# A change to a kernel

A Trainium2 kernel in Tile for eight cores. Each change is traced through the code before it is run; then its result is given, and at the end why.

## The inputs

From the reference program:

~~~python
D_MODEL = 1024
BATCH = 1
SEQ = 256
DEPTH = 1
CHUNK = 64
MIX_W = D_MODEL
POOL_W = MIX_W // 2
CONV_W = MIX_W - POOL_W
POOL_WINDOWS = (2, 4, 8, 16)
N_POOL_GROUPS = len(POOL_WINDOWS)
POOL_GROUP_W = POOL_W // N_POOL_GROUPS
N_CONV_GROUPS = 4
CONV_K = 3
IN_PROJ_W = POOL_W + 3 * CONV_W
MEM_LEN = 256
N_XHEADS = 4
XHEAD_DIM = D_MODEL // N_XHEADS
N_EXPERTS = 32
TOP_K = 4
D_FF = D_MODEL
SWIGLU_LIMIT = 7.0
SWIGLU_ALPHA = 1.702
EXPERT_BLOCK = 256
RMS_EPS = 1e-5
kernel_name = "hybrid_pool_conv_xattn_moe_encoder"
_drawn_inputs = setup_float32
def setup_float32(seed: int = 0) -> dict:
    key = jax.random.key(0)
    ks = jax.random.split(key, 24)
    f32 = jnp.float32
    nrm = lambda k, shape, scale: jax.random.normal(k, shape, f32) * scale
    gain = lambda k, shape: 1.0 + 0.05 * jax.random.normal(k, shape, f32)
    L = DEPTH
    return {
        "x": jax.random.normal(ks[0], (BATCH, SEQ, D_MODEL), f32),
        "mem": jax.random.normal(ks[1], (BATCH, MEM_LEN, D_MODEL), f32),
        "g_mix": gain(ks[2], (L, D_MODEL)),
        "w_in": nrm(ks[3], (L, D_MODEL, IN_PROJ_W), D_MODEL ** -0.5),
        "w_pool": nrm(ks[4], (L, N_POOL_GROUPS, POOL_GROUP_W, POOL_GROUP_W), POOL_GROUP_W ** -0.5),
        "pool_scale": 1.0 + 0.1 * jax.random.normal(ks[5], (L, POOL_W), f32),
        "conv_w": nrm(ks[6], (L, CONV_K, CONV_W), CONV_K ** -0.5),
        "w_out": nrm(ks[7], (L, MIX_W, D_MODEL), MIX_W ** -0.5),
        "g_xattn": gain(ks[8], (L, D_MODEL)),
        "g_mem": gain(ks[9], (L, D_MODEL)),
        "w_q": nrm(ks[10], (L, D_MODEL, D_MODEL), D_MODEL ** -0.5),
        "w_k": nrm(ks[11], (L, D_MODEL, D_MODEL), D_MODEL ** -0.5),
        "w_v": nrm(ks[12], (L, D_MODEL, D_MODEL), D_MODEL ** -0.5),
        "w_o": nrm(ks[13], (L, D_MODEL, D_MODEL), D_MODEL ** -0.5),
        "g_moe": gain(ks[14], (L, D_MODEL)),
        "w_router": nrm(ks[15], (L, D_MODEL, N_EXPERTS), D_MODEL ** -0.5),
        "b_router": nrm(ks[16], (L, N_EXPERTS), 0.01),
        "w_gate_up": nrm(ks[17], (L, N_EXPERTS, D_MODEL, 2 * D_FF), D_MODEL ** -0.5),
        "b_gate_up": nrm(ks[18], (L, N_EXPERTS, 2 * D_FF), 0.01),
        "w_down": nrm(ks[19], (L, N_EXPERTS, D_FF, D_MODEL), D_FF ** -0.5),
        "b_down": nrm(ks[20], (L, N_EXPERTS, D_MODEL), 0.01),
        "g_final": gain(ks[21], (D_MODEL,)),
    }
def setup_float32(seed=0):
    import zlib
    import numpy as np
    out = dict(_drawn_inputs(seed))
    spreads = {}
    factors = {'g_xattn': 3.219,
     'g_mem': 4.112,
     'b_gate_up': 35.745,
     'b_down': 40.721,
     'g_moe': 2.812,
     'b_router': 7.214}
    for name, (base, spread) in spreads.items():
        noise = np.random.default_rng([zlib.crc32(name.encode()), seed]).standard_normal(out[name].shape)
        drawn = base * np.exp(spread * noise) if base else spread * noise
        out[name] = __import__('jax').numpy.asarray(drawn.astype(out[name].dtype))
    for name, factor in factors.items():
        out[name] = (out[name] * factor).astype(out[name].dtype)
    return out
def setup_inputs():
    return {k: jnp.asarray(v).astype(jnp.bfloat16) for k, v in setup_float32(0).items()}
~~~

## The kernel

This version passes the check below. Parts that the changes do not touch are left out, as marked.

~~~python
import concourse.bass as bass
import concourse.tile as tile
from concourse import mybir
BF = mybir.dt.bfloat16
F16 = mybir.dt.float16
F32 = mybir.dt.float32
I32 = mybir.dt.int32
ALU = mybir.AluOpType
ACTF = mybir.ActivationFunctionType
AX = mybir.AxisListType
ET = mybir.EngineType
EPS = 1e-5
CAP = 64
OV = CAP
DEPTH = 4
RING = 28
A8 = ("core_a", "core_b", "hbm")
A4 = ("core_a", "core_b")
def input_shard_spec():
    return {
        "w_pool": (None, A4, "hbm", None),
        "pool_scale": (None, A4),
# ... lines 23 to 31 left out
def kernel(tc, ins, outs):
    nc = tc.nc
    out = outs[0]
    PE, DVE, ACT, POOL, SP = nc.tensor, nc.vector, nc.scalar, nc.gpsimd, nc.sync
    pid_sp = SP.partition_id()
    pid_v = DVE.partition_id()
    groups = [list(range(8))]
    def bc(ap, dim, n):
        a = ap.unsqueeze(dim)
        shape = list(a.shape)
        shape[dim] = n
        return a.broadcast_to(shape)
# ... lines 44 to 49 left out
    ):
        def big(shape=(128, 512), dt=F32, name="big"):
            return ps.tile(list(shape), dt, name=name, tag="big", bufs=2)
        def res(shape=(128, 512), dt=F32, name="res"):
            return ps.tile(list(shape), dt, name=name, tag="res", bufs=2)
        def misc(shape=(128, 512), dt=F32, name="misc"):
            return ps.tile(list(shape), dt, name=name, tag="misc", bufs=2)
        def gu(shape=(128, 512), dt=F32, name="gu"):
            return ps.tile(list(shape), dt, name=name, tag="gu", bufs=2)
        def slot():
            return ring.tile([128, 2048], BF, name="w")
        rowi = kp.tile([128, 256], F32, name="rowi")
        coli = kp.tile([128, 1], F32, name="coli")
        pi = kp.tile([128, 1], I32, name="pi")
        veca = kp.tile([32, 128], BF, name="veca")
        vecb = kp.tile([64, 128], BF, name="vecb")
        wtab = kp.tile([128, 8], F32, name="wtab")
        negh = kp.tile([128, 2], F32, name="negh")
# ... lines 68 to 70 left out
        for tt in range(2):
# ... lines 72 to 87 left out
        wpl = kp.tile([128, 128], BF, name="wpl")
        POOL.dma_start(out=wpl[0:64, :], in_=ins["w_pool"][0, 0])
        POOL.dma_start(out=wpl[64:128, :], in_=ins["w_pool"][0, 0])
        POOL.dma_start(out=vecb[16:24, :], in_=ins["g_mem"][0].rearrange("(r c) -> r c", c=128))
        POOL.dma_start(out=vecb[24:32, :], in_=ins["g_moe"][0].rearrange("(r c) -> r c", c=128))
# ... lines 93 to 96 left out
        mem = slot()[:].rearrange("p (a d) -> p a d", a=2)
        for tt in range(2):
# ... lines 99 to 107 left out
        gxa = kp.tile([128, 1024], BF, name="gxa")
        grow = kp.tile([1, 1024], BF, name="grow")
        SP.dma_start(out=grow[:], in_=ins["g_xattn"][0:1, :])
        wr = kp.tile([128, 8, 32], BF, name="wr")
        POOL.dma_start(out=wr[:], in_=ins["w_router"][0].rearrange("(k p) n -> p k n", p=128))
        brt = kp.tile([32, 32], BF, name="brt")
        POOL.dma_start(out=brt[:], in_=bc(ins["b_router"][0, :], 0, 32))
        bgu = kp.tile([128, 2048], BF, name="bgu")
        res_r = kp.tile([96, 1024], BF, name="res_r")
        res_l = kp.tile([96, 32], BF, name="res_l")
        gfin = kp.tile([32, 1024], BF, name="gfin")
        POOL.dma_start(out=res_r[64:96, :], in_=ins["b_down"][0])
        POOL.dma_start(out=gfin[:], in_=bc(ins["g_final"][:], 0, 32))
        T1 = kp.tile([128, 8, 2, 256], BF, name="T1")
        T2 = kp.tile([128, 8, 2, 256], BF, name="T2")
        pb_ = kp.tile([128, 4096], BF, name="partb")
        rb_ = kp.tile([128, 4096], BF, name="recvb")
        ab_ = kp.tile([128, 2112], BF, name="gathb")
# ... lines 126 to 131 left out
        recv5 = [rb_[:, h * 1024:(h + 1) * 1024].rearrange("p (a d) -> p a d", a=2) for h in range(2)]
        hn3a = ab_[:, 0:2112].rearrange("p (a d) -> p a d", a=2)
        fin = rb_[:, 2048:4096].rearrange("p (a d) -> p a d", a=2)
        recv6 = rb_[:, 0:2048].rearrange("p (a d) -> p a d", a=2)
        fin2 = ab_[:, 0:2048].rearrange("p (a d) -> p a d", a=2)
        hn2r = kp.tile([128, 2048], BF, name="hn2r")
        outs_ = hn2r[0:32, 0:1024]
        hn3s = hn2r[0:32, 0:1056]
        ident = kp.tile([128, 128], BF, name="ident")
        identf = kp.tile([128, 128], F32, name="identf")
        identh = kp.tile([128, 128], F16, name="identh")
        band = kp.tile([128, 2, 256], BF, name="band")
        inv = kp.tile([128, 256], F32, name="inv")
        pidf = kp.tile([128, 1], F32, name="pidf")
        winf = kp.tile([128, 1], F32, name="winf")
        gTa = kp.tile([128, 32], F32, name="gTa")
        gT = kp.tile([128, 64], F32, name="gT")
        sel = kp.tile([128, 2, 128], BF, name="sel")
        selx = kp.tile([128, 2, 128], BF, name="selx")
        sel3 = kp.tile([128, 128], BF, name="sel3")
        tri = kp.tile([128, 128], BF, name="tri")
        ones = kp.tile([128, 128], BF, name="ones")
        onef = kp.tile([128, 128], F32, name="onef")
        esel = kp.tile([128, 4, CAP], BF, name="esel")
        wrf = kp.tile([128, 8, 32], F32, name="wrf")
        brf = kp.tile([32, 32], F32, name="brf")
        zero = kp.tile([128, 32], BF, name="zero")
        DVE.memset(zero[:], 0.0)
        DVE.memset(ones[:], 1.0)
        DVE.memset(negh[:], -0.5)
        DVE.tensor_scalar(ident[:], rowi[:, 0:128], coli[:, 0:1], None, ALU.is_equal)
        DVE.tensor_copy(identf[:], ident[:])
        DVE.tensor_copy(pidf[:], rowi[:, bass.ds(pid_v, 1)])
        DVE.tensor_copy(winf[:], wtab[:, bass.ds(pid_v, 1)])
        cnt = wk.tile([128, 256], F32, name="cnt", tag="kb", bufs=10)
        DVE.tensor_scalar(cnt[:, 0:128], rowi[:, 0:128], 1.0, winf[:, 0:1], ALU.add, ALU.min)
        dd = wk.tile([128, 256], F32, name="dd", tag="kb", bufs=10)
        m2 = wk.tile([128, 256], F32, name="m2", tag="kb", bufs=10)
        DVE.tensor_scalar(dd[:, 0:144], rowi[:, 0:144], coli[:, 0:1], None, ALU.subtract)
        DVE.tensor_scalar(m2[:, 0:144], dd[:, 0:144], 0.0, None, ALU.is_ge)
        DVE.scalar_tensor_tensor(m2[:, 0:144], dd[:, 0:144], winf[:, 0:1], m2[:, 0:144], ALU.is_lt, ALU.mult)
        m1 = wk.tile([128, 128], F32, name="m1", tag="kb", bufs=10)
        DVE.memset(band[:, 0, 144:256], 0.0)
        DVE.tensor_copy(band[:, 0, 128:144], m2[:, 128:144])
        def row_square(src, ss, tt):
            jk = wk.tile([128, 1024], BF, name="jk")
            ACT.activation(jk[:], src[:, tt, :], ACTF.Square, accum_out=ss[:, tt:tt + 1])
        def rows_finish(ss, name):
            ms = wk.tile([128, 2], F32, name=name + "_ms")
            POOL.tensor_scalar(ms[:], ss[:], 1.0 / 1024, EPS, ALU.mult, ALU.add)
            r = wk.tile([128, 2], F32, name=name + "_r")
            POOL.tensor_tensor(r[:], ms[:], negh[:], ALU.pow)
            return r
        def raw_transpose(src):
            pts = [(big, misc)[h % 2]((128, 2, 256), BF, name="pt") for h in range(4)]
            for kt in range(8):
                for tt in range(2):
                    PE.transpose(pts[kt % 4][:, kt // 4, tt * 128:(tt + 1) * 128], src[:, tt, kt * 128:(kt + 1) * 128], ident[:])
            return pts
        def gained(pts, gain, dst, between=None):
            for kt in range(8):
                p = pts[kt % 4][:, kt // 4, :]
                g = gain[:, kt:kt + 1]
                ACT.activation(dst[:, kt, 0, :], p, ACTF.Copy, scale=g)
                DVE.scalar_tensor_tensor(dst[:, kt, 1, :], p, g, dst[:, kt, 0, :], ALU.mult, ALU.subtract)
                if kt == 3 and between is not None:
                    between()
        def warm(n, f=misc, into=None):
            src = T1[:, 7:8, :, :].rearrange("p a h t -> p (a h t)")
            if into is None:
                pw = f(name="pwarm")
                for _ in range(n):
                    PE.matmul(pw[:], ident[:], src, start=True, stop=True)
            else:
                for _ in range(n):
                    PE.matmul(into, zero[:], src, start=False, stop=False, skip_group_check=True)
        DVE.scalar_tensor_tensor(m1[:], dd[:, 0:128], 0.0, cnt[:, 0:128], ALU.is_equal, ALU.mult)
        DVE.tensor_tensor(band[:, 0, 0:128], m2[:, 0:128], m1[:], ALU.subtract)
        pva = gu((128, 32), BF, name="pva")
        PE.transpose(pva[:], veca[:], ident[0:32, 0:32])
        DVE.tensor_copy(gTa[:], pva[:])
        xpt = raw_transpose(x)
        xss = wk.tile([128, 2], F32, name="x_ss")
        row_square(x, xss, 0)
        DVE.scalar_tensor_tensor(band[:, 1, 128:256], dd[:, 0:128], 0.0, winf[:, 0:1].broadcast_to([128, 128]), ALU.is_equal, ALU.mult)
        DVE.tensor_tensor(band[:, 1, 128:256], m2[:, 0:128], band[:, 1, 128:256], ALU.subtract)
        DVE.reciprocal(inv[:, 0:16], cnt[:, 0:16])
        DVE.tensor_scalar(inv[:, 16:256], rowi[:, 16:256], 0.0, inv[:, 15:16], ALU.mult, ALU.add)
        gained(xpt, gTa, T1[:], between=lambda: row_square(x, xss, 1))
        rx = rows_finish(xss, "x")
        pin = [gu((128, 256), name="pin") for _ in range(2)]
        for kt in range(8):
            for hl in range(2):
                for tt in range(2):
                    PE.matmul(pin[tt][:], T1[:, kt, hl, tt * 128:(tt + 1) * 128], wi[:, kt, :],
                              start=kt == 0 and hl == 0, stop=kt == 7 and hl == 1)
        pvb = misc((128, 64), BF, name="pvb")
        PE.transpose(pvb[:], vecb[:], ident[0:64, 0:64])
        DVE.tensor_copy(gT[:], pvb[:])
        DVE.tensor_scalar(gT[:, 24:32], gT[:, 24:32], 32.0, None, ALU.mult)
        POOL.tensor_copy(woc[64:128, :], woc[0:64, :])
        uu = wk.tile([128, 2, 2, 64], BF, name="u")
        zg = wk.tile([128, 2, 128], F32, name="zg", tag="kb", bufs=10)
        gcs = wk.tile([128, 2, 64], F32, name="gcs")
        for tt in range(2):
            r = rx[:, tt:tt + 1]
            ACT.activation(uu[:, tt, 0, :], pin[tt][:, 0:64], ACTF.Copy, scale=r)
            DVE.scalar_tensor_tensor(uu[:, tt, 1, :], pin[tt][:, 0:64], r, uu[:, tt, 0, :], ALU.mult, ALU.subtract)
        for tt in range(2):
            r = rx[:, tt:tt + 1]
            ACT.activation(gcs[:, tt, :], pin[tt][:, 128:192], ACTF.Copy, scale=r)
            ACT.activation(zg[:, tt, 64:128], pin[tt][:, 64:128], ACTF.Copy, scale=r)
            DVE.scalar_tensor_tensor(zg[:, tt, 0:64], pin[tt][:, 192:256], r, gcs[:, tt, :], ALU.mult, ALU.mult)
        warm(8)
        pd = misc((64, 256), name="pd")
        for hl in range(2):
            PE.matmul(pd[:], uu[:, 0, hl, :], band[:, 0, :], start=hl == 0, stop=False)
        for hl in range(2):
            PE.matmul(pd[:, 128:256], uu[:, 1, hl, :], band[:, 1, 128:256], start=False, stop=hl == 1)
        pz = big((128, 256), name="pz")
        for tt in range(2):
            PE.transpose(pz[:, tt * 128:(tt + 1) * 128], zg[:, tt, :], identf[:])
        d2 = wk.tile([128, 256], BF, name="d2")
        ACT.copy(d2[0:64, :], pd[:])
        DVE.tensor_tensor(d2[64:128, :], pd[:], d2[0:64, :], ALU.subtract)
        pp = misc((128, 256), name="pp")
        PE.matmul(pp[:], wpl[:], d2[:], start=True, stop=True)
        warm(4, gu)
        zc = wk.tile([64, 256], F32, name="zc", tag="kb", bufs=10)
        ACT.activation(zc[:], pz[0:64, :], ACTF.Copy, scale=gT[0:64, 35:36])
        gbT = wk.tile([64, 256], F32, name="gbT", tag="kb", bufs=10)
        ACT.copy(gbT[:], pz[64:128, :])
        ypf = wk.tile([128, 256], F32, name="ypf", tag="kb", bufs=10)
        yp = wk.tile([128, 2, 256], BF, name="yp", tag="kb", bufs=10)
        DVE.scalar_tensor_tensor(ypf[:], pp[:], gT[:, 32:33], inv[:], ALU.mult, ALU.mult)
        ACT.copy(yp[:, 0, :], ypf[:])
        DVE.scalar_tensor_tensor(zc[:, 1:256], pz[0:64, 0:255], gT[0:64, 34:35], zc[:, 1:256], ALU.mult, ALU.add)
        DVE.scalar_tensor_tensor(zc[:, 2:256], pz[0:64, 0:254], gT[0:64, 33:34], zc[:, 2:256], ALU.mult, ALU.add)
        DVE.tensor_tensor(yp[:, 1, :], ypf[:], yp[:, 0, :], ALU.subtract)
        DVE.tensor_tensor(zc[:], zc[:], gbT[:], ALU.mult)
        yc = wk.tile([128, 256], BF, name="yc")
# ... lines 273 to 275 left out
        for tt in range(2):
            ts_ = slice(tt * 128, (tt + 1) * 128)
            for h in range(2):
                pb = (big, gu)[tt](name="pb")
                hs = slice(h * 512, (h + 1) * 512)
                PE.matmul(pb[:], yp[:, 0, ts_], wop[:, hs], start=True, stop=False)
                PE.matmul(pb[:], yp[:, 1, ts_], wop[:, hs], start=False, stop=False)
                pbs.append((pb, ts_, hs))
        for pb, ts_, hs in pbs:
            PE.matmul(pb[:], yc[:, ts_], woc[:, hs], start=False, stop=True)
        for i, (pb, ts_, hs) in enumerate(pbs):
            tt, h = i // 2, i % 2
            hi = part1[:, tt, h * 512:(h + 1) * 512]
            lo = part1[:, tt, 1024 + h * 512:1024 + (h + 1) * 512]
            ACT.copy(hi, pb[:])
            DVE.tensor_tensor(lo, pb[:], hi, ALU.subtract)
        p16 = wk.tile([128, 2], I32, name="p16")
        pm16 = wk.tile([128, 2], F32, name="pm16")
        pxo = wk.tile([128, 1], F32, name="pxo")
        DVE.tensor_single_scalar(p16[:, 0:1], pi[:], 15, ALU.bitwise_and)
        DVE.tensor_single_scalar(p16[:, 1:2], pi[:], 31, ALU.bitwise_and)
        DVE.tensor_copy(pm16[:], p16[:])
        DVE.scalar_tensor_tensor(pxo[:], pidf[:], -16.0, coli[:], ALU.mult, ALU.add)
        row16 = rowi[:, 0:16]
        for m in (sel, selx):
            DVE.memset(m[:], 0.0)
        for t in range(2):
            for m, c in ((selx, pxo[:, 0:1]), (sel, pm16[:, 0:1])):
                o = m[:, t, :].rearrange("p (g a t) -> p g a t", a=2, t=16)[:, :, t, :]
                DVE.tensor_scalar(o, bc(row16, 1, 4), c, None, ALU.is_equal)
        DVE.tensor_scalar(sel3[:].rearrange("p (g t) -> p g t", t=32), bc(rowi[:, 0:32], 1, 4), pm16[:, 1:2], None, ALU.is_equal)
        for h in range(2):
            pgx = misc(name="pgx")
            PE.matmul(pgx[:], ones[0:1, :], grow[:, h * 512:(h + 1) * 512], start=True, stop=True)
            DVE.tensor_scalar(gxa[:, h * 512:(h + 1) * 512], pgx[:], 32.0, None, ALU.mult)
        DVE.tensor_copy(identh[:], ident[:])
        hist = []
        def load_chunk(e, i):
            t = slot()
            for a in range(2):
                if i < 8:
                    src = ins["w_gate_up"][0, e, i * 128:(i + 1) * 128, a * 1024:(a + 1) * 1024]
                elif e < 3:
                    src = ins["w_down"][0, e, (i - 8) * 256 + a * 128:(i - 8) * 256 + (a + 1) * 128, :]
                else:
                    dh, r = (i - 8) // 2, ((i - 8) % 2) * 512 + a * 256
                    src = ins["w_down"][0, e, r:r + 256, dh * 512:(dh + 1) * 512].rearrange("(k p) d -> p k d", p=128)
                o = t[:, a * 1024:(a + 1) * 1024]
                if e == 3 and i >= 8:
                    o = o.rearrange("p (k d) -> p k d", k=2)
                d = SP.dma_start(out=o, in_=src)
                if len(hist) >= DEPTH:
                    tc.add_manual_dep(d.ins, hist[-DEPTH].ins.name,
                                      mybir.DependencyInfo(mybir.DependencyClass.Sync, mybir.DependencyReason.DATA),
                                      reason="load depth")
                hist.append(d)
            return t
        A2A = "R (S t) a d -> S (R t) a d"
        AG = "R (a t) d -> S (R t) a d"
        with tc.collective(replica_groups=groups, sems=9, shared_outs=[rb_[:], ab_[:]]) as cc:
            s1, s2, s3, s4, s5, s6, s7, s8, s9 = cc.sems
            def a2a(dst, src, sem, pat=A2A, buf=None):
                n = cc.remote_dma_broadcast_einops(dst, src, remote_sem=sem, rearrange=pat, sizes={"t": 16})
                cc.wait_inc(sem, n, acquire=[(rb_ if buf is None else buf)[:]])
            def ag(dst, src, sem):
                n = cc.remote_dma_broadcast_einops(dst, src, remote_sem=sem, repeat=AG, sizes={"t": 16})
                cc.wait_inc(sem, n, acquire=[dst])
            a2a(recv1, part1, s1)
            POOL.memset(onef[:], 1.0)
            mpt = raw_transpose(mem)
            mss = wk.tile([128, 2], F32, name="m_ss")
            pr = [res(name="pr") for _ in range(2)]
            for h in range(2):
                for tt in range(2):
                    PE.matmul(pr[h][:], selx[:, tt, :], x[:, tt, h * 512:(h + 1) * 512], start=tt == 0, stop=False,
                              skip_group_check=True)
            gained(mpt, gT[:, 16:24], T2[:])
            kT = kp.tile([128, 2, 2, 256], BF, name="kT")
            vv = kp.tile([128, 2, 256], F16, name="vv")
            pks = [gu((128, 256), name="pk") for _ in range(2)]
            pvs = [big((128, 256), name="pvv") for _ in range(2)]
            for i in range(4):
                kt, hl = i // 2, i % 2
                for dt_ in range(2):
                    PE.matmul(pks[dt_][:], wkk[:, kt, dt_ * 128:(dt_ + 1) * 128], T2[:, kt, hl, :], start=i == 0, stop=False)
            row_square(mem, mss, 0)
            row_square(mem, mss, 1)
            rm = rows_finish(mss, "m")
            def rows_square(pr, n, name):
                ss = [wk.tile([128, 1], F32, name=name + "_ss%d" % h) for h in range(2)]
                for h in range(2):
                    jk = wk.tile([128, 512], BF, name="jkq", tag="kb", bufs=10)
                    ACT.activation(jk[0:n, :], pr[h][0:n, :], ACTF.Square, accum_out=ss[h][0:n, :])
                ms = wk.tile([128, 1], F32, name=name + "_ms")
                DVE.tensor_scalar(ms[0:n, :], ss[0][0:n, :], ss[1][0:n, 0:1], 1024 * EPS, ALU.add, ALU.add)
                r = wk.tile([128, 1], F32, name=name + "_r")
                POOL.tensor_tensor(r[0:n, :], ms[0:n, :], negh[0:n, 0:1], ALU.pow)
                return r
            for h in range(2):
                for i in range(4):
                    tt, hl = i // 2, i % 2
                    c = hl * 1024 + h * 512
                    PE.matmul(pr[h][:], sel[:, tt, :], recv1[:, tt, c:c + 512], start=False, stop=i == 3,
                              skip_group_check=True)
            dgs = []
            for tt in range(2):
                dg = wk.tile([128, 128], F32, name="dg", bufs=2)
                DVE.tensor_scalar(dg[:], identf[:], rm[:, tt:tt + 1], None, ALU.mult)
                dgs.append(dg)
            for i in range(4, 16):
                kt, hl = i // 2, i % 2
                for dt_ in range(2):
                    PE.matmul(pks[dt_][:], wkk[:, kt, dt_ * 128:(dt_ + 1) * 128], T2[:, kt, hl, :], start=False, stop=i == 15)
            prb = misc((128, 256), name="prb")
            for tt in range(2):
                PE.matmul(prb[:, tt * 128:(tt + 1) * 128], onef[:], dgs[tt][:], start=True, stop=True)
# ... lines 392 to 396 left out
            hgt = wk.tile([128, 2, 512], F32, name="hg")
# ... lines 398 to 406 left out
            rmb = wk.tile([128, 256], F32, name="rmb", tag="kb", bufs=10)
            DVE.tensor_copy(rmb[:], prb[:])
            kfs = []
            for dt_ in range(2):
                kf = wk.tile([128, 256], F32, name="kf", tag="kb", bufs=10)
# ... lines 412 to 419 left out
            qT = kp.tile([128, 2, 2, 128], BF, name="qT")
# ... lines 421 to 443 left out
            nm = wk.tile([128, 1], F32, name="nm")
            sm = wk.tile([128, 1], F32, name="sm")
            rs = wk.tile([128, 1], F32, name="rs")
            DVE.tensor_reduce(nm[:], psc[:], AX.X, ALU.max, negate=True)
            pe_ = wk.tile([128, 256], F16, name="pe")
# ... lines 449 to 452 left out
            pT = kp.tile([128, 2, 128], F16, name="pT")
# ... lines 454 to 459 left out
            oT = wk.tile([128, 2, 128], F16, name="oT")
# ... lines 461 to 480 left out
            DVE.tensor_scalar(gfin[:], gfin[:], 32.0, None, ALU.mult)
            def bias_gate_up(e, pgu):
                for o, dst in zip((0, 1024), pgu):
                    for ft in range(8):
                        PE.matmul(dst[:, ft * CAP:(ft + 1) * CAP], bgu[:, o + ft * 128:o + (ft + 1) * 128], esel[:, e, :],
                                  start=ft == 0, stop=False, skip_group_check=True)
            for h in range(2):
                PE.matmul(pr[h][:], sel3[:], recv3[:, h * 512:(h + 1) * 512], start=False, stop=True, skip_group_check=True)
            h2 = wk.tile([32, 1024], F32, name="h2")
# ... lines 490 to 502 left out
            bias_gate_up(0, pgu0)
            warm(13, big)
            lg = wk.tile([32, 32], F32, name="lg")
            DVE.scalar_tensor_tensor(lg[:], pl[:], r2[:, 0:1], brf[:], ALU.mult, ALU.add)
            m8 = wk.tile([32, 8], F32, name="m8")
            DVE.max(m8[:], lg[:])
            nm0 = wk.tile([32, 1], F32, name="nm0")
            DVE.tensor_scalar(nm0[:], m8[:, 0:1], -1.0, None, ALU.mult)
            ex = wk.tile([32, 32], F32, name="ex")
            ACT.activation(ex[:], lg[:], ACTF.Exp, bias=nm0[:, 0:1])
            em = wk.tile([32, 32], F32, name="em")
            es = wk.tile([32, 1], F32, name="es")
            DVE.scalar_tensor_tensor(em[:], lg[:], m8[:, 3:4], ex[:], ALU.is_ge, ALU.mult, accum_out=es[:])
            er = wk.tile([32, 1], F32, name="er")
            DVE.reciprocal(er[:], es[:])
            DVE.tensor_scalar(hn3s[:, 1024:1056], em[:], er[:, 0:1], None, ALU.mult)
            ag(hn3a, hn3s, s4)
            pgt = misc((32, 32), BF, name="pgt")
            PE.transpose(pgt[:], hn3s[:, 1024:1056], ident[0:32, 0:32])
            DVE.tensor_copy(res_l[64:96, :], pgt[:])
            POOL.tensor_copy(res_l[0:64, :], sel3[0:64, 0:32])
            ACT.copy(res_r[0:32, :], h2[:])
            POOL.tensor_tensor(res_r[32:64, :], h2[:], res_r[0:32, :], ALU.subtract)
            extra = T2[:].rearrange("p k h t -> p (k h t)")[:, 2048:4096].rearrange("p (a d) -> p a d", a=2)
            myg = wk.tile([128, 2, 4], F32, name="myg")
            DVE.tensor_copy(myg[:], hn3a[:, :, bass.ds(pid_v * 4 + 1024, 4)])
            msk = wk.tile([128, 2, 4], BF, name="msk")
            DVE.tensor_scalar(msk[:], myg[:], 0.0, None, ALU.is_gt)
            ppos = misc((128, 2, 4), name="ppos")
            PE.matmul(ppos[:, 0, :], tri[:], msk[:, 0, :], start=True, stop=True)
            PE.matmul(ppos[:, 1, :], ones[:], msk[:, 0, :], start=True, stop=False)
            PE.matmul(ppos[:, 1, :], tri[:], msk[:, 1, :], start=False, stop=True)
            pos = wk.tile([128, 2, 4], F32, name="pos")
            DVE.tensor_scalar(pos[:], msk[:], -1024.0, 1024.0, ALU.mult, ALU.add)
            DVE.tensor_tensor(pos[:], pos[:], ppos[:], ALU.add)
            mska = wk.tile([128, 2, 32], BF, name="mska")
            pct = big((128, 32), name="pct")
            mxf = wk.tile([128, 1], F32, name="mxf")
            mxi = wk.tile([128, 1], I32, name="mxi")
            P = wk.tile([128, 2, 4, CAP], BF, name="P", tag="kb", bufs=10)
            for tt in range(2):
                DVE.tensor_tensor(P[:, tt, :, :], bc(rowi[:, 0:CAP], 1, 4),
                                  bc(pos[:, tt, :], 2, CAP), ALU.is_equal)
            xg = T2[:].rearrange("p k h t -> p (k h t)")[:, 0:2048].rearrange("p (k e c) -> p k e c", k=8, e=4)
            for k2 in range(4):
                px = (big, misc)[k2 % 2]((128, 2, 4 * CAP), name="px")
                for kk in range(2):
                    kt = k2 * 2 + kk
                    for tt in range(2):
                        PE.matmul(px[:, kk, :], hn3a[:, tt, kt * 128:(kt + 1) * 128],
                                  P[:, tt, :, :].rearrange("p e c -> p (e c)"),
                                  start=tt == 0, stop=tt == 1)
                for kk in range(2):
# ... lines 556 to 558 left out
                    if kk == 0:
                        DVE.tensor_scalar(o, px[:, kk, :], g, None, ALU.mult)
                    else:
                        ACT.activation(o, px[:, kk, :], ACTF.Copy, scale=g)
            GT = kp.tile([128, 4, 2, 128], BF, name="GT")[:]
            pG = misc((128, 4, 2, 128), BF, name="pG")
            Pgs = []
            for tt in range(2):
                Pg = wk.tile([128, 4, 2, CAP], BF, name="Pg", tag="kb", bufs=10)
                for dup in range(2):
                    DVE.tensor_tensor(Pg[:, :, dup, :], P[:, tt, :, :], bc(myg[:, tt, :], 2, CAP), ALU.mult)
                Pgs.append(Pg)
            def gate_transposes():
                for tt in range(2):
                    for e in range(4):
                        PE.transpose(pG[:, e, tt, :], Pgs[tt][:, e, :, :].rearrange("p a c -> p (a c)"), ident[:])
                DVE.tensor_copy(GT, pG[:])
            gus = T1[:].rearrange("p k h t -> p (k h t)").bitcast(F32)
# ... lines 577 to 580 left out
            def overflow(e):
# ... lines 582 to 588 left out
                G2 = wk.tile([hn, 2, 2, 128], BF, name="G2", tag="kb", bufs=10)
# ... lines 590 to 602 left out
                for ft in range(8):
# ... lines 604 to 609 left out
                    for s_ in range(2):
# ... lines 611 to 613 left out
                        for kt in range(8):
                            PE.matmul(p[:], blk[:, s_, kt, :], xg2[:, kt, :], start=False, stop=kt == 7)
                        ps2.append(p)
                    DVE.tensor_scalar(gl[:, 0:n], ps2[0][:], 7.0, None, ALU.min)
                    ACT.activation(sg[:, 0:n], gl[:, 0:n], ACTF.Silu, scale=1.702)
                    DVE.tensor_scalar(ul[:, 0:n], ps2[1][:], 7.0, -7.0, ALU.min, ALU.max)
                    DVE.scalar_tensor_tensor(av2[:, ft, :], ul[:, 0:n], 1.0, sg[:, 0:n], ALU.add, ALU.mult)
                for dh in range(2):
                    ds_ = slice(dh * 512, (dh + 1) * 512)
                    py2 = [misc(name="py2") for _ in range(2)]
                    for r in range(2):
                        wd = wsc.rearrange("p (k d) -> p k d", k=4)
                        POOL.dma_start(out=wd, in_=ins["w_down"][0, e, r * 512:(r + 1) * 512, ds_].rearrange("(k p) d -> p k d", p=128))
                        for k4 in range(4):
                            ft = r * 4 + k4
# ... lines 629 to 631 left out
                    for b in range(2):
                        y = wk.tile([hn, 512], BF, name="ys2", tag="kb", bufs=10)
                        ACT.activation(y[:], py2[b][0:hn, :], ACTF.Copy, scale=1 / 1.702)
                        ys2.append(y)
                    for tt in range(2):
                        p = big(name="pe2")
                        for b in range(2):
                            PE.matmul(p[:], G2[:, b, tt, :], ys2[b][:], start=b == 0, stop=b == 1)
                        DVE.tensor_tensor(extra[:, tt, ds_], extra[:, tt, ds_], p[:], ALU.add)
            def gate_up(e):
                w = wts[e]
                if e == 0:
                    pg, pu = pgu0
                else:
                    pg, pu = gu(name="pg"), gu(name="pu")
                    bias_gate_up(e, (pg, pu))
                for kt in range(8):
                    for o, dst in ((0, pg), (1024, pu)):
                        for ft in range(8):
                            PE.matmul(dst[:, ft * CAP:(ft + 1) * CAP], w[kt][:, o + ft * 128:o + (ft + 1) * 128],
                                      xg[:, kt, e, :], start=False, stop=kt == 7, skip_group_check=True)
                    if e == 3 and kt > 4:
                        warm(2)
                av = act[e] = wk.tile([128, 8, CAP], BF, name="av", tag="kb", bufs=10)
                av_ = av[:].rearrange("p f c -> p (f c)")
                for hf in range(2):
                    c = slice(hf * 256, (hf + 1) * 256)
                    DVE.tensor_scalar(gl[:, c], pg[:, c], 7.0, None, ALU.min)
                    ACT.activation(sg[:, c], gl[:, c], ACTF.Silu, scale=1.702)
                    DVE.tensor_scalar(ul[:, c], pu[:, c], 7.0, -7.0, ALU.min, ALU.max)
                    DVE.scalar_tensor_tensor(av_[:, c], ul[:, c], 1.0, sg[:, c], ALU.add, ALU.mult)
            def down(e):
                w, av = wts[e], act[e]
                py = misc((128, 512), name="py")
                for ft in range(8):
                    for dh in range(2):
                        PE.matmul(py[dh * 64:(dh + 1) * 64, :], av[:, ft, :],
                                  w[8 + ft // 2][:, (ft % 2) * 1024 + dh * 512:(ft % 2) * 1024 + (dh + 1) * 512],
                                  start=ft == 0, stop=ft == 7, tile_position=(0, dh * 64))
                ysb = wk.tile([128, 512], BF, name="ysb", tag="kb", bufs=10)
                DVE.tensor_scalar(ysb[:, 0:256], py[:, 0:256], 1 / 1.702, None, ALU.mult)
                ACT.activation(ysb[:, 256:512], py[:, 256:512], ACTF.Copy, scale=1 / 1.702)
                def combine():
                    if not acc:
                        acc.extend([f(name="acc") for _ in range(2)] for f in (res, big))
                    for tt in range(2):
                        for dh in range(2):
                            PE.matmul(acc[tt][dh][:], GT[dh * 64:(dh + 1) * 64, e, tt, :], ysb[dh * 64:(dh + 1) * 64, :],
                                      start=e == 0, stop=False, tile_position=(dh * 64, 0), skip_group_check=True)
                return combine
            ys3 = [wk.tile([128, 512], BF, name="ysb", tag="kb", bufs=10) for _ in range(2)]
            py3 = []
            def last_down_half(dh):
                w, av = wts[3], act[3]
                ds_ = slice(dh * 64, (dh + 1) * 64)
                py = misc((128, 512), name="py")
                py3.append(py)
                for ft in range(8):
                    PE.matmul(py[ds_, :], av[:, ft, :], w[8 + 2 * dh + ft // 4][:, (ft % 4) * 512:(ft % 4 + 1) * 512],
                              start=ft == 0, stop=ft == 7, tile_position=(0, dh * 64))
                DVE.tensor_scalar(ys3[dh][ds_, 0:256], py[ds_, 0:256], 1 / 1.702, None, ALU.mult)
                ACT.activation(ys3[dh][ds_, 256:512], py[ds_, 256:512], ACTF.Copy, scale=1 / 1.702)
            def last_combine(dh):
                ds_ = slice(dh * 64, (dh + 1) * 64)
                for tt in range(2):
                    PE.matmul(acc[tt][dh][:], GT[ds_, 3, tt, :], ys3[dh][ds_, :], start=False, stop=True,
                              tile_position=(dh * 64, 0), skip_group_check=True)
                DVE.tensor_copy(part5[dh][:, 0, :], acc[0][dh][:])
                ACT.copy(part5[dh][:, 1, :], acc[1][dh][:])
                return cc.remote_dma_broadcast_einops(recv5[dh], part5[dh], remote_sem=(s5, s7)[dh], rearrange=A2A,
                                                      sizes={"t": 16})
            gate_up(0)
            gate_transposes()
            gate_up(1)
            DVE.tensor_scalar(mska[:], hn3a[:, :, 1024:1056], 0.0, None, ALU.is_gt)
            for tt in range(2):
                PE.matmul(pct[:], ones[:], mska[:, tt, :], start=tt == 0, stop=tt == 1)
            DVE.tensor_reduce(mxf[:], pct[:], AX.X, ALU.max)
            DVE.tensor_copy(mxi[:], mxf[:])
            c0 = down(0)
            gate_up(2)
            c0()
            c1 = down(1)
            c2 = down(2)
            c1()
            c2()
            gate_up(3)
            prf = [gu(name="prf") for _ in range(2)]
            last_down_half(0)
            last_down_half(1)
            n5 = [last_combine(0), last_combine(1)]
            for dh in range(2):
                hs = slice(dh * 512, (dh + 1) * 512)
                PE.matmul(prf[dh][0:32, :], res_l[:], res_r[:, hs], start=True, stop=False, skip_group_check=True)
            warm(4, into=prf[1][0:32, :])
            def final_norm(recv, waits, dst, sem):
                for dh in range(2):
                    if waits is not None:
                        cc.wait_inc((s5, s7)[dh], waits[dh], acquire=[recv5[dh]])
                    for tt in range(2):
                        PE.matmul(prf[dh][0:32, :], sel[:, tt, 0:32], recv(dh, tt), start=False,
                                  stop=tt == 1, skip_group_check=True)
                r3 = rows_square(prf, 32, "h3")
                hg3 = [hgt[0:32, h, :] for h in range(2)]
                for h in range(2):
                    hs = slice(h * 512, (h + 1) * 512)
                    DVE.tensor_tensor(hg3[h], prf[h][0:32, :], gfin[:, hs], ALU.mult)
                DVE.tensor_scalar(outs_[:, 0:512], hg3[0], r3[0:32, 0:1], None, ALU.mult)
                ACT.activation(outs_[:, 512:1024], hg3[1], ACTF.Copy, scale=r3[0:32, 0:1])
                ag(dst, outs_, sem)
            out_v = out[0].rearrange("(a p) d -> p a d", p=128)
            final_norm(lambda dh, tt: recv5[dh][:, tt, :], n5, fin, s6)
            SP.dma_start(out=out_v, in_=fin)
            most = nc.values_load(mxi[0:1, 0:1], engines=(ET.PE, ET.DVE, ET.Activation, ET.Pool), min_val=0, max_val=256)
            with tc.If(most > OV, preferred_fallthrough_block=False):
                DVE.tensor_scalar(extra, fin, 0.0, 0.0, ALU.is_lt, ALU.mult)
                for e in range(4):
                    overflow(e)
                a2a(recv6, extra, s8)
                final_norm(lambda dh, tt: recv6[:, tt, dh * 512:(dh + 1) * 512], None, fin2, s9)
                POOL.dma_start(out=out_v, in_=fin2)
~~~

## The check

Each version is built for the chip and then run in the instruction-level simulator with its race detector on. The run must end, and the outputs must be finite and agree with the reference within bounds. A version can fail by a data race, a semaphore race, a deadlock, NaN or inf, wrong values, a read of memory that it has not written, or a refusal by the build. The simulator fills memory that was never written with NaN and refuses most reads of bytes that still belong to an earlier tile. Tile gives a tile its slot at its first write; tiles of one tag take their slots in the order in which the code first writes them, while other ready work may be reordered; a deadlock over slots is found when the kernel is built.

## Change 1, to the kernel above

~~~diff
--- before.py
+++ after.py
@@ -161,6 +161,20 @@
         DVE.memset(negh[:], -0.5)
         DVE.tensor_scalar(ident[:], rowi[:, 0:128], coli[:, 0:1], None, ALU.is_equal)
         DVE.tensor_copy(identf[:], ident[:])
+        p16 = wk.tile([128, 2], I32, name="p16")
+        pm16 = wk.tile([128, 2], F32, name="pm16")
+        pxo = wk.tile([128, 1], F32, name="pxo")
+        def sel_columns(m, c):
+            for t in range(2):
+                o = m[:, t, :].rearrange("p (g a t) -> p g a t", a=2, t=16)[:, :, t, :]
+                DVE.tensor_scalar(o, bc(rowi[:, 0:16], 1, 4), c, None, ALU.is_equal)
+        DVE.tensor_single_scalar(p16[:, 0:1], pi[:], 15, ALU.bitwise_and)
+        DVE.tensor_single_scalar(p16[:, 1:2], pi[:], 31, ALU.bitwise_and)
+        DVE.tensor_copy(pm16[:], p16[:])
+        POOL.memset(sel[:], 0.0)
+        POOL.memset(selx[:], 0.0)
+        DVE.tensor_scalar(sel3[:].rearrange("p (g t) -> p g t", t=32), bc(rowi[:, 0:32], 1, 4), pm16[:, 1:2], None, ALU.is_equal)
+        DVE.tensor_copy(identh[:], ident[:])
         DVE.tensor_copy(pidf[:], rowi[:, bass.ds(pid_v, 1)])
         DVE.tensor_copy(winf[:], wtab[:, bass.ds(pid_v, 1)])
         cnt = wk.tile([128, 256], F32, name="cnt", tag="kb", bufs=10)
@@ -230,6 +244,9 @@
         DVE.tensor_copy(gT[:], pvb[:])
         DVE.tensor_scalar(gT[:, 24:32], gT[:, 24:32], 32.0, None, ALU.mult)
         POOL.tensor_copy(woc[64:128, :], woc[0:64, :])
+        DVE.scalar_tensor_tensor(pxo[:], pidf[:], -16.0, coli[:], ALU.mult, ALU.add)
+        sel_columns(selx, pxo[:, 0:1])
+        sel_columns(sel, pm16[:, 0:1])
         uu = wk.tile([128, 2, 2, 64], BF, name="u")
         zg = wk.tile([128, 2, 128], F32, name="zg", tag="kb", bufs=10)
         gcs = wk.tile([128, 2, 64], F32, name="gcs")
@@ -289,26 +306,10 @@
             lo = part1[:, tt, 1024 + h * 512:1024 + (h + 1) * 512]
             ACT.copy(hi, pb[:])
             DVE.tensor_tensor(lo, pb[:], hi, ALU.subtract)
-        p16 = wk.tile([128, 2], I32, name="p16")
-        pm16 = wk.tile([128, 2], F32, name="pm16")
-        pxo = wk.tile([128, 1], F32, name="pxo")
-        DVE.tensor_single_scalar(p16[:, 0:1], pi[:], 15, ALU.bitwise_and)
-        DVE.tensor_single_scalar(p16[:, 1:2], pi[:], 31, ALU.bitwise_and)
-        DVE.tensor_copy(pm16[:], p16[:])
-        DVE.scalar_tensor_tensor(pxo[:], pidf[:], -16.0, coli[:], ALU.mult, ALU.add)
-        row16 = rowi[:, 0:16]
-        for m in (sel, selx):
-            DVE.memset(m[:], 0.0)
-        for t in range(2):
-            for m, c in ((selx, pxo[:, 0:1]), (sel, pm16[:, 0:1])):
-                o = m[:, t, :].rearrange("p (g a t) -> p g a t", a=2, t=16)[:, :, t, :]
-                DVE.tensor_scalar(o, bc(row16, 1, 4), c, None, ALU.is_equal)
-        DVE.tensor_scalar(sel3[:].rearrange("p (g t) -> p g t", t=32), bc(rowi[:, 0:32], 1, 4), pm16[:, 1:2], None, ALU.is_equal)
         for h in range(2):
             pgx = misc(name="pgx")
             PE.matmul(pgx[:], ones[0:1, :], grow[:, h * 512:(h + 1) * 512], start=True, stop=True)
-            DVE.tensor_scalar(gxa[:, h * 512:(h + 1) * 512], pgx[:], 32.0, None, ALU.mult)
-        DVE.tensor_copy(identh[:], ident[:])
+            ACT.activation(gxa[:, h * 512:(h + 1) * 512], pgx[:], ACTF.Copy, scale=32.0)
         hist = []
         def load_chunk(e, i):
             t = slot()
@@ -342,13 +343,13 @@
                 cc.wait_inc(sem, n, acquire=[dst])
             a2a(recv1, part1, s1)
             POOL.memset(onef[:], 1.0)
-            mpt = raw_transpose(mem)
-            mss = wk.tile([128, 2], F32, name="m_ss")
             pr = [res(name="pr") for _ in range(2)]
             for h in range(2):
                 for tt in range(2):
                     PE.matmul(pr[h][:], selx[:, tt, :], x[:, tt, h * 512:(h + 1) * 512], start=tt == 0, stop=False,
                               skip_group_check=True)
+            mpt = raw_transpose(mem)
+            mss = wk.tile([128, 2], F32, name="m_ss")
             gained(mpt, gT[:, 16:24], T2[:])
             kT = kp.tile([128, 2, 2, 256], BF, name="kT")
             vv = kp.tile([128, 2, 256], F16, name="vv")
@@ -536,7 +537,6 @@
             DVE.tensor_scalar(pos[:], msk[:], -1024.0, 1024.0, ALU.mult, ALU.add)
             DVE.tensor_tensor(pos[:], pos[:], ppos[:], ALU.add)
             mska = wk.tile([128, 2, 32], BF, name="mska")
-            pct = big((128, 32), name="pct")
             mxf = wk.tile([128, 1], F32, name="mxf")
             mxi = wk.tile([128, 1], I32, name="mxi")
             P = wk.tile([128, 2, 4, CAP], BF, name="P", tag="kb", bufs=10)
@@ -650,12 +650,11 @@
                         for ft in range(8):
                             PE.matmul(dst[:, ft * CAP:(ft + 1) * CAP], w[kt][:, o + ft * 128:o + (ft + 1) * 128],
                                       xg[:, kt, e, :], start=False, stop=kt == 7, skip_group_check=True)
-                    if e == 3 and kt > 4:
-                        warm(2)
                 av = act[e] = wk.tile([128, 8, CAP], BF, name="av", tag="kb", bufs=10)
                 av_ = av[:].rearrange("p f c -> p (f c)")
-                for hf in range(2):
-                    c = slice(hf * 256, (hf + 1) * 256)
+                nh = 2 if e == 3 else 1
+                for hf in range(nh):
+                    c = slice(hf * 512 // nh, (hf + 1) * 512 // nh)
                     DVE.tensor_scalar(gl[:, c], pg[:, c], 7.0, None, ALU.min)
                     ACT.activation(sg[:, c], gl[:, c], ACTF.Silu, scale=1.702)
                     DVE.tensor_scalar(ul[:, c], pu[:, c], 7.0, -7.0, ALU.min, ALU.max)
@@ -703,11 +702,6 @@
             gate_up(0)
             gate_transposes()
             gate_up(1)
-            DVE.tensor_scalar(mska[:], hn3a[:, :, 1024:1056], 0.0, None, ALU.is_gt)
-            for tt in range(2):
-                PE.matmul(pct[:], ones[:], mska[:, tt, :], start=tt == 0, stop=tt == 1)
-            DVE.tensor_reduce(mxf[:], pct[:], AX.X, ALU.max)
-            DVE.tensor_copy(mxi[:], mxf[:])
             c0 = down(0)
             gate_up(2)
             c0()
@@ -715,15 +709,23 @@
             c2 = down(2)
             c1()
             c2()
+            pct = misc((128, 32), name="pct")
+            DVE.tensor_scalar(mska[:], hn3a[:, :, 1024:1056], 0.0, None, ALU.is_gt)
+            for tt in range(2):
+                PE.matmul(pct[:], ones[:], mska[:, tt, :], start=tt == 0, stop=tt == 1)
+            DVE.tensor_reduce(mxf[:], pct[:], AX.X, ALU.max)
+            DVE.tensor_copy(mxi[:], mxf[:])
             gate_up(3)
             prf = [gu(name="prf") for _ in range(2)]
             last_down_half(0)
             last_down_half(1)
-            n5 = [last_combine(0), last_combine(1)]
             for dh in range(2):
                 hs = slice(dh * 512, (dh + 1) * 512)
                 PE.matmul(prf[dh][0:32, :], res_l[:], res_r[:, hs], start=True, stop=False, skip_group_check=True)
-            warm(4, into=prf[1][0:32, :])
+            n5 = [last_combine(0)]
+            warm(2, into=prf[1][0:32, :])
+            n5.append(last_combine(1))
+            warm(3, into=prf[1][0:32, :])
             def final_norm(recv, waits, dst, sem):
                 for dh in range(2):
                     if waits is not None:
@@ -731,11 +733,11 @@
                     for tt in range(2):
                         PE.matmul(prf[dh][0:32, :], sel[:, tt, 0:32], recv(dh, tt), start=False,
                                   stop=tt == 1, skip_group_check=True)
-                r3 = rows_square(prf, 32, "h3")
                 hg3 = [hgt[0:32, h, :] for h in range(2)]
                 for h in range(2):
                     hs = slice(h * 512, (h + 1) * 512)
                     DVE.tensor_tensor(hg3[h], prf[h][0:32, :], gfin[:, hs], ALU.mult)
+                r3 = rows_square(prf, 32, "h3")
                 DVE.tensor_scalar(outs_[:, 0:512], hg3[0], r3[0:32, 0:1], None, ALU.mult)
                 ACT.activation(outs_[:, 512:1024], hg3[1], ACTF.Copy, scale=r3[0:32, 0:1])
                 ag(dst, outs_, sem)
~~~

### Trace

1. The diff, hunk by hunk.
 - a) `p16`, `pm16`, `pxo` (wk), the helper `sel_columns`, the masks, `sel3` and `identh` move to just after `identf`. The zeroing of `sel` and `selx` moves from DVE to POOL.
 - b) `pxo` and both `sel_columns` calls go after the `woc` copy.
 - c) The old block goes, with the name `row16`. `gxa` is written by ACT instead of DVE.
 - d) The four `pr` matmuls per call site (tag res) go before `raw_transpose(mem)` (tags big, misc).
 - e) `pct` loses its big tile; the count block moves after `c2()`, with `pct` in misc.
 - f) `gate_up` loses `warm(2)`, and for e below 3 processes 512 columns at once.
 - g) The `prf` bias matmuls (gu) go before the last combines; the warms become 2 and 3.
 - h) In `final_norm`, `rows_square` follows the `hg3` products.

2. Hunk a, sources. `p16` reads `pi`, and `sel3` reads `rowi`. The lines that fill them are left out (68 to 70 or nearby). The unchanged line `DVE.tensor_scalar(ident[:], rowi[:, 0:128], coli[:, 0:1], ...)` stands directly above, so `rowi` and `coli` are filled by then. Is `pi` filled that early? It is allocated with them and no printed line after line 87 writes it; its writer is in an omitted stretch, all of which ahead of this point is lines 68 to 107 and 126 to 131. The old first reader came at about line 292. The omitted lines 273 to 275 lie between, among the `yc` and `pbs` work, an unlikely place for the writer of an index column. The printed text gives no fault.

3. Hunks a and b, values. `pm16` column 0 is p mod 16, column 1 is p mod 32, both fp32. `sel_columns(selx, pxo)`: for t = 0, `o` is the view (g=4, a=2, t=16) at a=0, shape [128,4,16]; for t = 1 it is a=1. The input `bc(rowi[:, 0:16], 1, 4)` is [128,4,16]. Four blocks of 16 columns at offsets 0, 32, 64, 96 for t = 0, and 16, 48, 80, 112 for t = 1. This is what the removed loop wrote. `pxo` = coli - 16·pid, from `pidf`, which is written in hunk a's trailing context, ahead of hunk b.

4. Does the zeroing land before the ones? The memset is on POOL, the compare on DVE, and both touch `sel`. The write-after-write pair is on one tile, and Tile emits the semaphore for it. POOL writes SBUF only, bf16, which is legal. The unwritten columns of `sel` stay 0 for the matmuls, as the whole tile is cleared. Closed.

5. Is a name lost? `row16` had its only printed use inside the removed loop. Omitted lines after it might use it; none is shown, and the printed masks there use `rowi` slices directly, such as `rowi[:, 0:CAP]`. `p16`, `pm16`, `pxo` keep their names and tile count, so space does not grow.

6. Hunk c. `ACT.activation(gxa[...], pgx[:], ACTF.Copy, scale=32.0)` reads fp32 PSUM and writes bf16 SBUF. The Trainium skill's ScalarE page gives `func(scale * in + bias)`, and ScalarE may read PSUM. `pgx` is 1.0 times a bf16 gain; times 32 it is exact. The next misc tiles wait for ACT instead of DVE. ACT has right before this the `part1` copies of `pbs`, whose matmuls are already issued on PE. No cycle.

7. Hunk d. `pr` is two res banks, each with `start=tt == 0`, in its own 2 KiB bank. Nothing earlier printed uses res, so the slots are free at first write. `selx` is complete far earlier. `x` is read by PE sooner than before, so its ring slot is released no later in queue order. `recv1` is not read by these matmuls; the accumulation onto `pr` with `sel` stays after. The second-stage matmuls use `start=False`, and no matmul with start enters those banks between, since big, misc, gu and res are separate slots (2 each, eight banks). Closed.

8. Hunk e, slots. Misc in order of first write: py(0), py(1), py(2), pct, py of half 0, py of half 1. With two slots, pct needs py(1) gone: it is read by the DVE scale and the ACT copy into `ysb`, both queued before. Half 0 needs py(2) gone, half 1 needs pct gone: its last reader is `DVE.tensor_reduce(mxf...)`, queued ahead of gate_up(3)'s DVE work. PE waits on earlier DVE and ACT work, and that DVE work waits on `mska` and the two pct matmuls. No loop. In big, the two acc tiles at `c0()` now follow the px and warm tiles without pct between, one tenant fewer.

9. Hunk e, data. Are the gates in `hn3a[:, :, 1024:1056]` intact when read later? `ab_` has `fin2` as the next printed remote destination, sent on s9 inside the `If`, after s8 exchanges. A peer needs this core's s8 data before it can finish, and this core enters that branch only after `most` is loaded from `mxi`. `fin` and `recv5` are in `rb_`. So no remote write overlaps. `mxi` is written before `values_load`. Closed.

10. Hunk f. nh = 1: slice 0:512; nh = 2 for e = 3: 0:256 and 256:512. `pg` and `pu` are [128,512]; `gl`, `sg`, `ul` had columns up to 512 already. Their definitions are left out, but the same bytes are touched. In one trip, `gl` is read by ACT then overwritten by the next expert: same tracked tile, as before. The removed `warm(2)` leaves no result that anyone reads.

11. Hunk g. `prf` takes the gu slots of pg(3) and pu(3), whose readers produce `av`, which last_down_half needs earlier on PE. So the bias matmul waits on nothing new. It reads `res_l` and `res_r`, all 96 rows written at the gate stage and by the `b_down` load. Could a combine clear `prf`'s bits? `start=True` appears once per prf bank; the combines write acc banks with `start=False`. The warms write `prf[1][0:32, :]` after its start matmul, adding `zero` times T1's last kt block. Is that block finite? In bytes it is 7168 to 8191 per partition. The old `warm(4, into=...)` read the same block at the same phase, and `gl`, `sg`, `ul` are unchanged in extent, so no new writer intervenes. The added product is 0.

12. Row tiles. `acc[tt][dh]` receives only `tile_position=(dh * 64, 0)` writes, so no bank meets two row tiles, which the PSUM page of the Trainium skill warns against. The reorder puts only `prf[1]` matmuls between, in another bank. `n5` still holds index 0 for s5, index 1 for s7; each remote send follows its own part5 copies. Wait counts are unchanged.

13. Hunk h. DVE reads `prf[h]` first, then ACT squares it: one bank, two engines, which the skill says collide even read against read. Tile orders same-bank pairs of two engines within a tensor, in the new order. DVE's `ms` then waits on ACT, which waits on earlier DVE reads: no cycle. `outs_` still follows `r3` and `hg3`. In the second call the same order holds, and `prf` is accumulated only after the reads. The `jkq` tiles keep their place in kb relative to other kb tiles, since `hg3` is in `hgt`.

14. Weighing. No certain or possible fault stands in printed lines. The riskiest new access is `pct` in misc between py(2) and the last halves; it is closed by `DVE.tensor_reduce(mxf[:], pct[:], ...)` being queued before the work that the next misc tile depends on. What remains are omitted lines that might use `row16` or fill `pi` late. The forecast is a pass.

Verdict before the run: it passes the check (chance of passing: 90 in 100).

### Result

The version passed the check.

## Why change 1 passed

A near version deadlocked:

~~~text
concourse.bass_interp.DeadlockException: Deadlock detected!
Tile pct_801 (needed by I-1510, InstMatmult from kernel.py::715) is waiting for a slot of tag 'big' of pool 'ps' (bufs=2); all of that tag's slots are held by acc_1455, acc_1456.
If the tiles on a line above must be live at the same time, raise bufs= for their tag or give some of them another tag.
Core 0, ins I-1511, InstMatmult from kernel.py::715 deadlocked waiting for instruction I-1510, InstMatmult from kernel.py::715 to start in instruction I-1511
Core 0, ins I-1512, InstTensorReduce from kernel.py::716 deadlocked waiting for instruction I-1511, InstMatmult from kernel.py::715 to complete in instruction I-1512
[cut]
~~~

From that version to this one:

~~~diff
--- before.py
+++ after.py
@@ -538,5 +538,4 @@
             DVE.tensor_tensor(pos[:], pos[:], ppos[:], ALU.add)
             mska = wk.tile([128, 2, 32], BF, name="mska")
-            pct = big((128, 32), name="pct")
             mxf = wk.tile([128, 1], F32, name="mxf")
             mxi = wk.tile([128, 1], I32, name="mxi")
@@ -711,4 +710,5 @@
             c1()
             c2()
+            pct = misc((128, 32), name="pct")
             DVE.tensor_scalar(mska[:], hn3a[:, :, 1024:1056], 0.0, None, ALU.is_gt)
             for tt in range(2):
~~~

The riskiest place is the slot of `pct` after its matmuls move behind `c2()`. By then the first `combine()`, run as `c0()`, has executed `acc.extend([f(name="acc") for _ in range(2)] for f in (res, big))`, so two `acc` tiles hold both `big` slots. They stay live until `last_combine` copies them out, after `gate_up(3)`. A `pct` first written between those points can never get a `big` slot.

The near version shows this: it keeps `pct = big((128, 32), name="pct")`, and the build stops with `pct_801` waiting on tag 'big', "held by acc_1455, acc_1456". That the loop closes through PE is likely: the later matmuls that would finish `acc` stand behind the blocked one in PE's order. The message is cut before that part.

The version here writes `pct = misc((128, 32), name="pct")`. `misc` tiles there are short-lived: the `py` tile two places earlier is released once `ysb` is filled, and `pct` itself once `DVE.tensor_reduce(mxf[:], pct[:], AX.X, ALU.max)` has read it. The latter frees its slot for the second `last_down_half`. The rule, that a tile takes a slot at first write and waits while all of its tag's slots are held, comes from the message and the stated Tile behaviour.

On a chip. No chip run of this version is shown, and a pass in the simulator leaves that open.

The trace in hindsight. The forecast was right. Step 8 decided it: it listed the `misc` tenants and found each released by earlier work. It treated `big` only as "one tenant fewer" and did not say that `acc` would fill both slots.

Step 2 rested on the left-out writer of `pi`; steps 5 and 10 on unseen uses and definitions. The pass settles those for the simulator.

To carry over. When a tile's first write is moved later, check which tiles of its tag are already live there and whether their release depends on work queued behind that write.
